# A change to a kernel

A Trainium2 kernel in Tile. Each change is traced through the code before it is run; then its result is given, and at the end why.

## The inputs

From the reference program:

~~~python
D_MODEL = 1024
BATCH = 1
SEQ = 256
DEPTH = 2
GRID_W = 64
CTX_LEN = 256
ROPE_THETA = 10000.0
NORM_EPS = 1e-6
LB_FLOOR = 1e-30
Q_BLOCK = 128
CHUNK = 64
DA_HEADS = 4
DA_QK_DIM = 64
DA_V_DIM = 2 * DA_QK_DIM
HG_HEADS = 4
HG_K_DIM = 64
HG_V_DIM = 64
GD_HEADS = 4
GD_K_DIM = 64
GD_V_DIM = 64
GD_CONV = 3
FFN_CONV = 3
D_FF = 2816
DA_QK_W = DA_HEADS * 2 * DA_QK_DIM
DA_V_W = DA_HEADS * DA_V_DIM
HG_K_W = HG_HEADS * HG_K_DIM
HG_V_W = HG_HEADS * HG_V_DIM
GD_K_W = GD_HEADS * GD_K_DIM
GD_V_W = GD_HEADS * GD_V_DIM
MIX_W = DA_V_W + HG_V_W + GD_V_W
IN_SPLIT = (DA_QK_W, DA_QK_W, DA_V_W, HG_K_W, HG_V_W, 2 * HG_K_W, HG_V_W,
            2 * GD_K_W + GD_V_W, 2 * GD_HEADS, 2 * GD_HEADS, GD_V_W)
IN_COLS = sum(IN_SPLIT)
F32 = jnp.float32
kernel_name = "hybrid_diffattn_hgrn2_gdn_convffn_dit"
_drawn_inputs = setup_inputs
def setup_inputs(seed: int = 0) -> dict:
    key = jax.random.key(seed)
    ks = jax.random.split(key, 24)
    def nrm(k, shape, s):
        return jax.random.normal(k, shape, F32) * s
    dt = jnp.exp(jax.random.uniform(ks[15], (DEPTH, 2, GD_HEADS), F32, math.log(1e-3), math.log(1e-1)))
    return {
        'x': nrm(ks[0], (BATCH, SEQ, D_MODEL), 1.0),
        'c': nrm(ks[1], (BATCH, D_MODEL), 1.0),
        'ctx': nrm(ks[2], (BATCH, CTX_LEN, D_MODEL), 1.0),
        'c_ctx': nrm(ks[3], (D_MODEL,), 1.0),
        'ada_w': nrm(ks[4], (DEPTH, D_MODEL, 6 * D_MODEL), 0.5 * D_MODEL ** -0.5),
        'ada_b': nrm(ks[5], (DEPTH, 6 * D_MODEL), 0.01),
        'norm_g': 1.0 + nrm(ks[6], (DEPTH, 4, D_MODEL), 0.02),
        'w_in': nrm(ks[7], (DEPTH, D_MODEL, IN_COLS), D_MODEL ** -0.5),
        'w_out': nrm(ks[8], (DEPTH, MIX_W, D_MODEL), MIX_W ** -0.5),
        'da_lambda': nrm(ks[9], (DEPTH, 4, DA_QK_DIM), 0.1),
        'da_subln_g': 1.0 + nrm(ks[10], (DEPTH, DA_V_DIM), 0.02),
        'hg_lb_logits': nrm(ks[11], (DEPTH, 2, HG_K_W), 0.1),
        'hg_norm_g': 1.0 + nrm(ks[12], (DEPTH, HG_V_DIM), 0.02),
        'gd_conv_w': nrm(ks[13], (DEPTH, GD_CONV, 2 * GD_K_W + GD_V_W), GD_CONV ** -0.5),
        'gd_a_log': jnp.log(jax.random.uniform(ks[14], (DEPTH, 2, GD_HEADS), F32, 1.0, 16.0)),
        'gd_dt_bias': dt + jnp.log(-jnp.expm1(-dt)),
        'gd_norm_g': 1.0 + nrm(ks[16], (DEPTH, GD_V_DIM), 0.02),
        'ffn_w_up': nrm(ks[17], (DEPTH, D_MODEL, 2 * D_FF), D_MODEL ** -0.5),
        'ffn_conv_w': nrm(ks[18], (DEPTH, FFN_CONV, 2 * D_FF), FFN_CONV ** -0.5),
        'ffn_conv_b': nrm(ks[19], (DEPTH, 2 * D_FF), 0.01),
        'ffn_w_down': nrm(ks[20], (DEPTH, D_FF, D_MODEL), D_FF ** -0.5),
    }
def setup_inputs(seed=0):
    import zlib
    import numpy as np
    out = dict(_drawn_inputs(seed))
    spreads = {}
    factors = {'norm_g': 2.873,
     'da_lambda': 4.228,
     'da_subln_g': 8.0,
     'hg_lb_logits': 8.0,
     'hg_norm_g': 8.0,
     'gd_norm_g': 8.0,
     'ffn_conv_b': 8.0}
    for name, (base, spread) in spreads.items():
        noise = np.random.default_rng([zlib.crc32(name.encode()), seed]).standard_normal(out[name].shape)
        drawn = base * np.exp(spread * noise) if base else spread * noise
        out[name] = jnp.asarray(drawn.astype(out[name].dtype))
    for name, factor in factors.items():
        out[name] = (out[name] * factor).astype(out[name].dtype)
    return out
~~~

## The kernel

This version passes the check below. Parts that the changes do not touch are left out, as marked.

~~~python
import itertools
import math
from contextlib import ExitStack
import numpy as np
import concourse.bacc as bacc
import concourse.bass as bass
import concourse.tile as tile
from concourse import mybir
from concourse.bass_utils import run_bass_kernel_spmd
F32 = mybir.dt.float32
F32R = mybir.dt.float32r
U32 = mybir.dt.uint32
# ... lines 13 to 15 left out
PSUM = bass.MemoryType.PSUM
P = 128
D = 1024
KT = 8
DEPTH = 2
NCTX = 256
NTOK = 512
# ... lines 23 to 30 left out
R2, RAW, WHI, WLO = 16, 4, 3, 2
W = ("raw", "whi", "wlo")
SPLIT = 4
BANKS = 'dh'
EDGE = (
    dict(mul=1, add=2, norm=4, lo=1, acc=1, dy=0, dx=0, wlo=2, nxt=0, fill=2, rate=5, hold=0),
    dict(mul=4, add=0, norm=3, lo=1, acc=1, dy=1, dx=0, wlo=2, nxt=0, fill=2, rate=36, hold=0),
    dict(mul=3, add=0, norm=3, lo=1, acc=0, dy=1, dx=8, wlo=2, nxt=2, fill=2, rate=5, hold=1),
    dict(mul=3, add=0, norm=3, lo=1, acc=0, dy=1, dx=0, wlo=2, nxt=0, fill=2, rate=5, hold=0),
)
RATE = ((103, 222, 32, 70, 10, 20), (90, 192, 89, 122, 3, 8))
# ... lines 42 to 45 left out
def in_columns():
# ... lines 47 to 55 left out
    for h2 in range(2):
        for kind in (ga, gb):
            for d in range(2):
                for hp in range(2):
                    ab.append(kind + d * 4 + hp * 2 + h2)
# ... lines 61 to 63 left out
for _name, _w in (("g", 32), ("adab", 48), ("subln", 1), ("lbl", 4), ("hgn", 1), ("gdn", 1),
# ... lines 65 to 70 left out
for _name, _w in (("ident", 128), ("ones", 128), ("sel", 2), ("sel8", 16), ("eps", 1), ("one", 1), ("bones", 128),
                  ("perm", 128), ("i64", 64), ("inc2", 128), ("ninc2", 128), ("pstr2", 128),
                  ("hgm", 6 * 64), ("cos", 256), ("sin", 256)):
# ... lines 74 to 76 left out
C_EARLY = C_OFF["bones"][0]
def constants():
# ... lines 79 to 83 left out
    put("ident", np.eye(P))
    put("ones", 1.0)
    same = (i[:, None] // 64) == (i[None] // 64)
    put("bones", same)
# ... lines 88 to 102 left out
    hg = []
    for lev in range(LEVELS):
        b = 1 << lev
        sib = (r // (2 * b)) == (j // (2 * b))
        rl, jl = (r // b) % 2 == 0, (j // b) % 2 == 0
        hg.append(sib & (rl != jl))
    put("hgm", np.concatenate(hg, 1))
    n_freq = 16
    freq = np.float32(10000.0) ** (-np.arange(n_freq, dtype=np.float32) / np.float32(n_freq))
# ... lines 112 to 115 left out
    put("eps", EPS)
    put("one", 1.0)
    put("sel", i[:, None] % 32 == np.arange(2)[None])
    put("sel8", i[:, None] % 16 == np.arange(16)[None])
    return c
TABLES = {"le": "natural_log_exp_and_others", "silu": "silu_and_others", "sig": "sigmoid_and_others"}
def order_of(d):
    return list(range(8)) if d == 0 else [3, 2, 1, 0, 7, 6, 5, 4]
class Kernel:
    def __init__(self, ctx, tc, I, out, dbg=None):
        self.tc, self.nc, self.I, self.out, self.dbg = tc, tc.nc, I, out, dbg
        self.table, self.table_ins, self.members, self.prev_members = None, None, [], []
        E = ctx.enter_context
# ... lines 129 to 143 stand in the diff
        t = self.pg(tag, name)
        return [t[:, :512], t[:, 512:]]
    def small(self, tag, w, bufs=2):
        return self.pool.tile([P, w], F32, tag=f"s{tag}", bufs=bufs, name=self.nm("s" + tag))
    def bank(self, p, name):
        return self.ps[p].tile([P, 512], F32, tag="b", name=self.nm(name))
    def dump(self, name, ap):
        if self.dbg is not None and name in self.dbg:
            self.nc.sync.dma_start(self.dbg[name], ap)
    def _dep(self, ins, names):
        x = getattr(ins, "ins", ins)
        for n in names:
            self.tc.add_manual_dep(
                x, n, mybir.DependencyInfo(mybir.DependencyClass.NoSync, mybir.DependencyReason.DATA), reason="table order")
        return x.name
    def tables(self, want):
# ... lines 160 to 162 left out
        names = list(self.members)
        if self.table_ins is not None:
            names.append(self.table_ins)
# ... lines 166 to 168 left out
    def act(self, out, in_, func, scale=1.0, bias=None, accum_out=None):
        want = {AF.Exp: "le", AF.Ln: "le", AF.Silu: "silu", AF.Sigmoid: "sig"}.get(func)
        kw = {}
        if bias is not None:
            kw["bias"] = bias
        if accum_out is not None:
            kw["accum_out"] = accum_out
        if want is not None:
            self.tables(want)
        ins = self.nc.scalar.activation(out, in_, func, scale=scale, **kw)
        if want is not None:
            self.members.append(self._dep(ins, [self.table_ins]))
# ... lines 181 to 193 left out
    def load_x(self, ly):
        self.x = []
        for k in range(KT):
            t = self.tmp("r2", "x")
            if ly == 0:
                self.nc.sync.dma_start(t, self.I["xT"][:, k, :])
            else:
                self.nc.sync.dma_start(t[:, NCTX:], self.xs[:, k, :])
            self.x.append(t)
    def C(self, name, a=0, b=None):
        o, w = C_OFF[name]
        return self.c[:, o + a:o + (w if b is None else b)]
    def V(self, ly, name, a=0, b=None):
        o, w = V_OFF[name]
        return self.v[ly][:, o + a:o + (w if b is None else b)]
    def load_raw(self, src, cols, tag="raw"):
        raw = self.pg(tag, "raw")
        self.nc.sync.dma_start(raw[:, :cols], src)
        return raw
    def wload(self, src, kg=8, m=128, pool=0, tags=W):
        nc = self.nc
        cols = kg * m
        raw = self.load_raw(src, cols, tags[0])
        hi = self.pg(tags[1], "whi", F32R)
        lo = self.pg(tags[2], "wlo", F32R)
        nc.scalar.copy(hi[:, :cols], raw[:, :cols])
        cut = (kg - pool) * m
        for e, a, b in ((nc.gpsimd, cut, cols), (nc.vector, 0, cut)):
            if a < b:
                e.tensor_sub(lo[:, a:b], raw[:, a:b], hi[:, a:b].bitcast(F32))
        view = lambda t: t[:, :cols].rearrange("p (k m) -> p k m", m=m)
        return view(hi), view(lo)
    def dense(self, ps, w, acts, lo, hi, order=None, first=True, last=True):
        nc = self.nc
        wh, wl = w
        ks = list(order or range(len(acts)))
        for k in ks:
            ah, al = acts[k][:, 0, lo:hi], acts[k][:, 1, lo:hi]
            nc.tensor.matmul(ps, wh[:, k, :], ah, start=first and k == ks[0], stop=False)
            nc.tensor.matmul(ps, wl[:, k, :], ah, start=False, stop=False)
            nc.tensor.matmul(ps, wh[:, k, :], al, start=False, stop=last and k == ks[-1])
# ... lines 235 to 245 left out
    def split_act(self, page, src, lo, hi, eng="v"):
# ... lines 247 to 251 left out
    def ada(self, ly, blocks, tags=("raw",), bank="d"):
        nc = self.nc
        mod = self.mod[ly]
# ... lines 255 to 267 left out
                nc.tensor.transpose(ps2[:, 128 * i:128 * i + 128], st[:, i * 128:(i + 1) * 128], self.C("ident"))
# ... lines 269 to 273 left out
    def ada_unit(self, u):
        nc = self.nc
        mod = self.mod[0]
        ps = self.bank("g", "ada")
# ... lines 278 to 315 left out
    def sumsq_mm(self, acc, src, a, b, last):
        if "ps" not in acc:
            acc["ps"] = self.bank("a", "ss")
            first = True
        else:
            first = False
        self.nc.tensor.matmul(acc["ps"][:, a:b], self.C("ones"), src[:, a:b], start=first, stop=last)
# ... lines 323 to 355 left out
    def norm_mod(self, ly, which, pages, k, r, a, b, e, A=None):
# ... lines 357 to 359 left out
        for s, c, d in self.streams(a):
            if c < b:
                B = self.ada_col(ly, 0 if which == 0 else 3, k, s)
                hi, lo = pages[k][:, 0, c:d], pages[k][:, 1, c:d]
# ... lines 364 to 369 left out
                    (nc.gpsimd if e["lo"] else nc.vector).tensor_sub(lo, t[:, c:d], hi.bitcast(F32))
# ... lines 371 to 397 left out
    def conv3(self, dst, ps, w3, bias):
# ... lines 399 to 405 left out
        pv = ps.rearrange("p (s t) -> p s t", s=n)
# ... lines 407 to 410 left out
        ps = self.bank("d", "in")
# ... lines 412 to 419 left out
    def proj_part(self, ly, idx, hT, a, b, dst, pool=0):
        w = self.wload(self.I["w_in"][ly, idx], 8, 128, pool or (EDGE[1]["nxt"] if b - a == 256 else 0))
        ps = self.bank("d", "in")
# ... lines 423 to 428 left out
    def head_end(self, o, gcol, gate, inv_n, ones, lo, p, tag, mtag):
        nc = self.nc
        sq = self.tmp(tag, "fsq")
        ps2 = self.bank(p, "fin")
        page = self.act_page(mtag, "mix")
        for s, a, b in self.streams(lo):
            nc.scalar.activation(sq[:, a:b], o[:, a:b], AF.Square)
            nc.tensor.matmul(ps2[:, a:b], ones, sq[:, a:b], start=True, stop=True)
        for s, a, b in self.streams(lo):
            self.act(sq[:, a:b], ps2[:, a:b], AF.Ln, scale=inv_n, bias=self.C("eps"))
            self.act(sq[:, a:b], sq[:, a:b], AF.Exp, scale=-0.5)
            nc.vector.scalar_tensor_tensor(o[:, a:b], o[:, a:b], gcol, sq[:, a:b], ALU.mult, ALU.mult)
            if gate is not None:
                nc.vector.tensor_mul(o[:, a:b], o[:, a:b], gate[:, a:b])
            self.split_act(page, o[:, a:b], a, b, "g")
        return page
    def bmm(self, pv, L, R, items):
        for n, c in enumerate(items):
            l, r = L(c), R(c)
            for h in (0, 64):
                self.nc.tensor.matmul(pv[h:h + 64, n], l[h:h + 64], r[h:h + 64], start=True, stop=True)
    def relay(self, p, dst, srcs):
        nc = self.nc
        ps = self.bank(p, "rel")
        n = 0
        for t, a, b in srcs:
            for c in range(a, b, 128):
                nc.tensor.transpose(ps[:, 128 * n:128 * n + 128], t[:, c:c + 128], self.C("ident"))
                n += 1
        pv = ps.rearrange("p (n e) -> p n e", e=128)
        dv = dst.rearrange("p (n two e) -> p n two e", two=2, e=64)
        for h in range(2):
            for q in range(2):
                o, i = dv[64 * h:64 * h + 64, :, q, :], pv[64 * q:64 * q + 64, :, 64 * h:64 * h + 64]
                if h == q:
                    nc.scalar.copy(o, i)
                else:
                    nc.vector.tensor_copy(o, i)
    def gdn_gates(self, ly, ab):
        nc = self.nc
        ps = self.bank("g", "abt")
        pv = ps[:, 0:64].rearrange("p (c j) -> p c j", j=8)
# ... lines 471 to 477 left out
        for hp in range(2):
            for d in range(2):
                j = d * 2 + hp
                src = lambda j: pv[:, :, j].rearrange("p (hf c) -> p hf c", hf=2)
# ... lines 482 to 495 left out
        for hp in range(2):
# ... lines 497 to 499 left out
        ps = self.bank("g", "gc")
        pg = ps[:, 0:64]
        lv = la.rearrange("p (q s c) -> p q s c", s=2, c=4)
        for s in range(2):
            po = pg[:, 16 * s:16 * s + 16].rearrange("p (q c) -> p q c", c=4)
            for h in (0, 64):
                nc.tensor.matmul(po[h:h + 64], self.C("inc2", 64 * s, 64 * s + 64)[h:h + 64], lv[h:h + 64, :, s, :], start=True, stop=True)
        nc.tensor.matmul(pg[:, 32:64], self.C("bones"), la, start=True, stop=True)
        gc = self.small("gc", 32)
        nc.vector.tensor_copy(gc.rearrange("p (q s c) -> p s q c", s=2, c=4), pg[:, 0:32].rearrange("p (s q c) -> p s q c", s=2, c=4))
        kd = self.small("kd", 32)
# ... lines 511 to 517 left out
    def gdn(self, ly, hp, G, kq, v, last, res):
# ... lines 519 to 522 left out
        hgm = self.C("hgm").rearrange("p (l t) -> p l t", t=64)
# ... lines 524 to 527 left out
            nc.tensor.matmul(ps[:, l:], self.C("bones"), sq[:, l:], start=True, stop=True)
# ... lines 529 to 533 left out
        for hf in range(2):
# ... lines 535 to 539 left out
            two = lambda ap: ap.unsqueeze(1).to_broadcast([P, 2, 4, 64])
# ... lines 541 to 546 left out
            nc.tensor.matmul(pb, self.C("bones"), E1, start=True, stop=True)
# ... lines 548 to 585 left out
            for lev in range(LEVELS):
                b = 1 << lev
                def joint(c0, c1, bit0):
                    ap = MT[:, 256 * bit0 + 64 * c0:256 * bit0 + 64 * c0 + 1]
                    return bass.AP(tensor=ap.tensor, offset=ap.offset,
                                   ap=[list(ap.ap[0]), [2 * b, (c1 - c0) * 32 // b], [b + (256 if bit0 == 0 else -256), 2], [1, b]])
                nb = lambda t: t.rearrange("p (n two b) -> p n two b", two=2, b=b)
                rt = self.tmp("g2", "rt")[:, 0:256]
                if lev:
                    ps = self.bank("g", "rt")
                    self.bmm(ck(ps), lambda c: Nv[:, c, :], lambda c: joint(c, c + 1, 0), range(4))
                    src = ps[:, 0:256]
                else:
                    src = mtx
# ... lines 600 to 608 left out
                ps2 = self.bank("g", "dT")
                self.bmm(ck(ps2), lambda c: ck(Mx)[:, c, :], lambda c: ck(rt)[:, c, :], range(4))
                nc.vector.tensor_tensor(joint(0, 4, 0), joint(0, 4, 0), nb(ps2[:, 0:256]), ALU.subtract)
                yield
            pF = self.pg("g", "gF")
            kt, R, U, Sst = pF[:, 0:512], pF[:, 512:1024], X, pC[:, 512:1024]
            def scaled(dst, src, n):
                nc.gpsimd.tensor_tensor(s4(dst), two(src), sel(n).rearrange("p (s c) -> p s c", s=2).unsqueeze(3).to_broadcast([P, 2, 4, 64]), ALU.mult)
            scaled(R, vtok, "beta")
            scaled(kt, ktok, "kd")
            yield
            rv, uv, kv, sv = ck(R), ck(U), ck(kt), ck(Sst)
            def pair(t, i):
                ap = t[:, 64 * (3 - i):64 * (3 - i) + 1]
                return bass.AP(tensor=ap.tensor, offset=ap.offset, ap=[list(ap.ap[0]), [64 + 128 * i, 2], [1, 64]])
            if carry is not None:
                nc.vector.tensor_copy(pair(Sst, 0), ck(carry))
            for i in range(4):
                js = (3 - i, 4 + i)
                if hf or i:
                    ps = self.bank("g", "ks")
                    pv = ck(ps)
                    self.bmm(pv, lambda j: kc[:, j % 4, :], lambda j: sv[:, j, :], js)
                    for s in range(2):
                        j = js[s]
                        nc.vector.scalar_tensor_tensor(rv[:, j, :], pv[:, s, :], sel("nbe")[:, j:j + 1], rv[:, j, :], ALU.mult, ALU.add)
                    yield
                ps = self.bank("g", "vn")
                self.bmm(ck(ps), lambda j: MTv[:, j, :], lambda j: rv[:, j, :], js)
                nc.scalar.copy(pair(U, i), ck(ps[:, 0:128]))
# ... lines 639 to 641 left out
                ps2 = self.bank("g", "kv")
                p2 = ck(ps2)
                self.bmm(p2, lambda j: kv[:, j, :], lambda j: uv[:, j, :], js)
                if i == 3:
                    carry = self.small("Scar", 128, 1)
                dst = pair(Sst, i + 1) if i < 3 else ck(carry)
                if hf == 0 and i == 0:
                    nc.vector.tensor_copy(dst, p2[:, 0:2])
                else:
                    for s in range(2):
                        nc.vector.scalar_tensor_tensor(dst[:, s], sv[:, js[s], :], gl[:, js[s]:js[s] + 1], p2[:, s, :], ALU.mult, ALU.add)
# ... lines 653 to 655 left out
            po = self.bank("g", "go")
            pv = ck(po)
            for c in range(4):
                items = []
                for s in (1, 0):
                    j = 4 * s + c
                    items.append((uv[:, j, :], SC[:, j, :]))
                    if hf or (c if s == 1 else 3 - c):
                        items.append((sv[:, j, :], qe[:, j, :]))
                for n, (l, r) in enumerate(items):
                    for h in (0, 64):
                        nc.tensor.matmul(pv[h:h + 64, c, :], l[h:h + 64], r[h:h + 64], start=n == 0, stop=n == len(items) - 1)
            if o is None:
                o = self.tmp("r2", "go")
                res[hp] = o
            nc.scalar.copy(o[:, 256 * hf:256 * hf + 256], po[:, 0:256])
            yield
    def hgrn_lb(self):
        nc = self.nc
        l = [self.V(i, "lbl") for i in range(DEPTH)]
# ... lines 676 to 685 left out
        self.lbs = []
        for ly in range(DEPTH):
            lb = self.cp.tile([P, 4], F32, name=f"lb{ly}")
            om = self.cp.tile([P, 4], F32, name=f"om{ly}")
            fl = self.cp.tile([P, 4], F32, name=f"fl{ly}")
            if ly == 0:
                nc.vector.tensor_sub(lb, e0, e0)
            else:
                nc.vector.tensor_add(lb, e0, e1)
                nc.vector.tensor_sub(lb, lb, e0)
            nc.vector.tensor_scalar(om, lb, -1.0, 1.0, ALU.mult, ALU.add)
            nc.vector.tensor_scalar(fl, lb, 1e-30, None, ALU.max)
            self.lbs.append((om, fl))
# ... lines 699 to 806 stand in the diff
        lt = self.tmp("d2", "lam")
        nc.sync.dma_start(lt[:, :256], self.I["lam"][ly])
        l = lt[:, :256].rearrange("p (a b d) -> p a b d", a=2, b=2)
        pr = lt[:, 256:384].rearrange("p (a d) -> p a d", a=2)
        nc.vector.tensor_tensor(pr, l[:, :, 0, :], l[:, :, 1, :], ALU.mult)
        s = self.small("ls", 2)
        nc.vector.reduce_sum(s, pr, axis=AX.X)
        self.act(s, s, AF.Exp)
        nl = self.cp.tile([P, 1], F32, name=f"nlam{ly}")
        nc.vector.tensor_sub(nl, s[:, 1:2], s[:, 0:1])
        nc.vector.tensor_scalar(nl, nl, -lam_init, None, ALU.add)
        gs = self.cp.tile([P, 1], F32, name=f"subg{ly}")
        nc.vector.tensor_scalar(gs, self.V(ly, "subln"), 1.0 - lam_init, None, ALU.mult)
        return nl, gs
    def da_values(self, dv):
        ps = self.bank("a", "vt")
        for tt in range(4):
            self.nc.tensor.transpose(ps[:, 128 * tt:128 * tt + 128], dv[:, 128 * tt:128 * tt + 128], self.C("ident"))
        vt = self.tmp("vt", "vt")
        self.nc.scalar.copy(vt, ps)
        return vt
    def rope(self, t):
        nc = self.nc
        t = t[:, NCTX:]
        ps = self.bank("a", "rope")
        nc.tensor.matmul(ps[:, :256], self.C("perm"), t, start=True, stop=True)
        r = self.tmp("d2", "rope")[:, :256]
        nc.vector.tensor_tensor(r, ps[:, :256], self.C("sin"), ALU.mult)
        nc.vector.tensor_tensor(t, t, self.C("cos"), ALU.mult)
        nc.vector.tensor_tensor(t, t, r, ALU.add)
    def da(self, ly, h, q, k, vt, nl, gs, last, res):
        nc = self.nc
        lo = NCTX if last else 0
        o = self.tmp("r2", "do")
        for s, a, b in self.streams(lo):
            nk = 2 if s == 0 else 4
            wts = []
            for qt in range(2):
                e, rc = [], []
                for m in range(2):
                    ps = self.bank("a", "sc")
# ... lines 848 to 851 left out
                    nc.vector.tensor_scalar(mx, mx, -0.125, None, ALU.mult)
                    em = self.tmp("d2", "em")[:, :128 * nk]
# ... lines 854 to 856 left out
                    e.append(em)
                    rc.append(sm)
                nc.vector.tensor_tensor(rc[1], rc[1], nl, ALU.mult)
                nc.vector.tensor_scalar(e[0], e[0], rc[0], None, ALU.mult)
                nc.vector.scalar_tensor_tensor(e[0], e[1], rc[1], e[0], ALU.mult, ALU.add)
                yield
                pt = self.bank("a", "wt")
                for kk in range(nk):
                    nc.tensor.transpose(pt[:, 128 * kk:128 * kk + 128], e[0][:, 128 * kk:128 * kk + 128], self.C("ident"))
                wt = self.tmp("r2", "wt")
                nc.scalar.copy(wt[:, :128 * nk], pt[:, :128 * nk])
                wts.append(wt)
                yield
            po = self.bank("a", "do")
            for qt in range(2):
                for kk in range(nk):
                    nc.tensor.matmul(po[:, 128 * qt:128 * qt + 128], vt[:, 128 * kk:128 * kk + 128], wts[qt][:, 128 * kk:128 * kk + 128],
                                     start=kk == 0, stop=kk == nk - 1)
            nc.scalar.copy(o[:, a:b], po[:, :256])
            yield
        res[h] = self.head_end(o, gs, None, 1.0 / 128, self.C("ones"), lo, "a", "r2", "qk")
        yield
    def weave(self, *lists, until=None, fill=0):
        gens = [[g, n, 0.0] for g, n in lists]
        stop = lists[until][0] if until is not None else None
        if fill and self.fill is not None:
            gens.append([self.fill, fill, 0.0])
        while any(x[0] is not self.fill for x in gens):
            x = min(gens, key=lambda x: x[2])
# ... lines 886 to 888 left out
            except StopIteration:
                gens.remove(x)
                if x[0] is self.fill:
                    self.fill = None
                if x[0] is stop:
                    return
    def drain(self):
        if self.fill is not None:
            self.weave((self.fill, 1))
            self.fill = None
    def mixers(self, ly, hT, last, pending):
        nc = self.nc
        rate = RATE[ly]
        qlo = NCTX if last else 0
        ab = self.tmp("r2", "ab")
        kq = [self.pg("kq", "kq").rearrange("p (s t) -> p s t", s=2) for hp in range(2)]
        gv = [self.tmp("r2", "gv") for hp in range(2)]
        gg, hg, hq = [[None] * 2 for i in range(3)]
        hf = [None] * 4
        R = {}
        tiles = []
        for hp in range(2):
            tiles += [(GD_K + hp, kq[hp][:, 0, :]), (GD_Q + hp, kq[hp][:, 1, :]), (GD_V + hp, gv[hp])]
        late = [(base + i, (l, i)) for base, l, n in ((HG_F, hf, 4), (HG_Q, hq, 2), (HG_G, hg, 2), (GD_G, gg, 2)) for i in range(n)]
        def part(idx, dst, a, b, pool=0):
            if a >= qlo or idx // 2 not in (GD_Q // 2, GD_G // 2, HG_Q // 2, HG_G // 2):
                if isinstance(dst, tuple):
                    l, i = dst
                    if l[i] is None:
                        l[i] = self.tmp("r2", "raw")
                    dst = l[i]
                yield from self.proj_part(ly, idx, hT, a, b, dst, pool)
        def finish(idx, dst, ps, a, b):
            if idx < GD_G:
                self.conv3(dst[:, a:b], ps[:, a:b], [self.V(ly, "cw", 3 * idx + j, 3 * idx + j + 1) for j in range(3)], None)
            else:
                self.evac(idx, dst[:, a:b], ps[:, a:b])
        def ab_proj(a, b):
            raw = self.load_raw(self.I["w_ab"][ly], 128).rearrange("p (k j) -> p k j", j=16)[:, 0:KT]
            w = self.pg("g", "wab", F32R)[:, :256].rearrange("p (k s j) -> p k s j", s=2, j=16)
            nc.scalar.copy(w[:, :, 0, :], raw)
            nc.vector.tensor_sub(w[:, :, 1, :], raw, w[:, :, 0, :].bitcast(F32))
            ps = self.bank("g", "ab")
# ... lines 932 to 935 left out
            nc.scalar.copy(ab[0:32, a:b], ps[0:32, a:b])
        def head(a, b, more):
            ab_proj(a, b)
            yield
            for n, (idx, dst) in enumerate(tiles + more):
                yield from part(idx, dst, a, b)
        def first():
            todo = list(zip(tiles, "ddaahh"))
            tags = [("raw", "qk", "fk")] * 4 + [("raw", "qk", "whi"), ("raw", "whi", "wlo")]
            run = []
            for v in range(KT + AHEAD):
                if v < KT:
                    pending.ada(v)
                    for (idx, dst), p in todo[TPU * v:TPU * v + TPU]:
                        w = self.wload(self.I["w_in"][ly, idx], tags=tags[len(run)])
                        run.append([idx, dst, self.bank(p, "in"), w, 0])
# ... lines 952 to 954 left out
                for x in run if u > 0 else ():
                    idx, dst, ps, w, done = x
                    self.dense(ps, w, hT, 0, NTOK, range(done, u), first=done == 0, last=u == KT)
                    x[4] = u
            ab_proj(0, NTOK)
            for idx, dst, ps, w, _ in run:
                finish(idx, dst, ps, 0, NTOK)
            yield
        def tail():
            for n, (idx, dst) in enumerate(late):
                yield from part(idx, dst, NCTX if last and n < 4 else qlo if n >= 4 else 0, NTOK, 8 if n < TPOOL and not last else 0)
        if last:
            self.weave((head(0, NCTX, late[:4]), EDGE[1]["rate"]), (pending, 16))
            self.weave((head(NCTX, NTOK, []), 1))
        else:
            self.weave((first(), 1))
        for idx, dst in tiles:
            l = qlo if idx // 2 == GD_Q // 2 else 0
            self.act(dst[:, l:], dst[:, l:], AF.Silu)
        G = self.gdn_gates(ly, ab)
        nl, gs = self.da_lambda(ly)
        mix = {}
        def gd():
            for hp in range(2):
                go = {}
                yield from self.gdn(ly, hp, G, kq[hp], gv[hp], last, go)
                mix[6 + hp] = self.head_end(go[hp], self.V(ly, "gdn"), gg[hp], 1.0 / 64, self.C("bones"), qlo, "g", "r2", "g")
                yield
        gd = gd()
        self.weave((tail(), 30), (gd, rate[5]), until=0)
        for t in hq + hg + gg:
            self.act(t[:, qlo:], t[:, qlo:], AF.Silu)
        FK = self.hgrn_gates(ly, hf)
        vts = {}
        def in_proj():
            seq = [("hi", HG_I, i, 0) for i in range(2)]
            for i in range(4):
                seq += [("dk", DA_K, i, 0), ("dv", DA_V, i, 0), ("dq", DA_Q, i, qlo)]
            for n, base, i, lo in seq:
                if n == "dk":
                    page = self.pg("qk", "qk")
                t = {"dk": lambda: page[:, :512], "dq": lambda: page[:, 512:]}.get(n, lambda: self.tmp("r2", "raw"))()
                yield from self.proj_copy(ly, base + i, hT, lo, t)
                if n in ("dk", "dq"):
                    self.rope(t)
# ... lines 1000 to 1016 stand in the diff
        return [mix[i] for i in range(8)]
    def ada_gen(self, blocks, bank="d", tags=("raw",)):
        for ly, j in blocks:
            self.ada(ly, [j], tags, bank)
            yield
    def out_proj(self, ly, mix, ss, a, b):
        for m in range(KT):
            e = EDGE[2 * ly]
            w = self.wload(self.I["w_out"][ly, m], pool=e["wlo"])
            ps = self.bank(BANKS[m % 2] if a and not ly else "d", "op")
            self.dense(ps[:, a:b], w, mix, a, b, ORDER)
            self.nc.scalar.activation(self.ys[m][:, a:b], ps[:, a:b], AF.Copy, scale=self.ada_gate(ly, 0)[:, m, a // 256:a // 256 + 1])
            self.sumsq_add(ss, "hv", m, ps[:, a:b], a, b, e["dy"], e["acc"])
            yield
    def sub_end(self, ly, which, ss, s, a, b, pages):
        e = EDGE[2 * ly + which]
        yield from self.residual(ly, which, self.ys, ss, s, a, b, e)
        if pages is not None:
            yield from self.norm_all(ly + which, 1 - which, pages, a, b, e)
    def sub_layer(self, ly, which, lo, work, pages):
        chain = None
        for s, a, b in self.streams(lo):
            ss = {}
            gens = [(work(ss, a, b), KT)]
            if chain is not None:
                gens.append((chain, 16))
            self.weave(*gens, fill=EDGE[2 * ly + which]["fill"] if chain is not None else 0)
            chain = self.sub_end(ly, which, ss, s, a, b, pages)
        return chain
    def ffn_up(self, ly, f, half, hT, a, b, u):
        ft = half * 22 + f
        w = self.wload(self.I["w_up"][ly, ft], pool=EDGE[2 * ly]["nxt"] if b - a == 256 else 0)
        ps = self.bank(BANKS[half], "up")
        self.dense(ps[:, a:b], w, hT, a, b)
        self.conv3(u[:, a:b], ps[:, a:b], [self.V(ly, "fw", 3 * ft + j, 3 * ft + j + 1) for j in range(3)],
                   self.V(ly, "fb", ft, ft + 1))
    def ffn_gate(self, us, lo):
# ... lines 1054 to 1056 left out
        self.split_act(page, us[0][:, lo:], lo, NTOK, "g")
        return page
    def ffn(self, ly, hT, lo, pending):
        nc = self.nc
        ys = None
        if lo:
            self.weave((pending, 16), fill=EDGE[2 * ly]["fill"])
            self.drain()
        gates = []
        def up_to(n):
            while len(gates) < n:
                us = self.halves("qk", "u")
                for half in range(2):
                    self.ffn_up(ly, len(gates), half, hT, lo, NTOK, us[half])
                gates.append(self.ffn_gate(us, lo))
        if lo == 0:
            us = [self.halves("qk", "u") for i in range(SPLIT)]
            def part(a, b):
                for i in range(SPLIT):
                    for half in range(2):
                        self.ffn_up(ly, i, half, hT, a, b, us[i][half])
                        yield
            self.weave((part(0, NCTX), EDGE[0]["rate"]), (pending, 16), fill=EDGE[2 * ly]["fill"])
            self.weave((part(NCTX, NTOK), 8), fill=EDGE[2 * ly]["fill"])
            self.drain()
            gates += [self.ffn_gate(u, lo) for u in us]
        for gi, (f0, fn) in enumerate(GROUPS):
            up_to(min(22, f0 + fn + 1))
            gT = gates[f0:f0 + fn]
            if ys is None:
                ys = self.ys = [self.tmp("r2", "yf") for m in range(KT)]
            def down(ss, a, b):
                for m in range(KT):
                    e = EDGE[2 * ly + 1]
                    tags = ("raw", "qk", "qk") if gi == 2 and a == lo and m in (2, 3) else W
                    w = self.wload(self.I[f"w_down{gi}"][ly, m], fn, pool=e["wlo"] if b - a == 256 else 0, tags=tags)
                    ps = self.bank(BANKS[m % 2], "dn")
# ... lines 1094 to 1096 left out
                    else:
                        nc.vector.tensor_tensor(ys[m][:, a:b], ys[m][:, a:b], ps[:, a:b], ALU.add)
                    if ss is not None:
                        self.sumsq_add(ss, "hv", m, ys[m][:, a:b], a, b, e["dy"], e["acc"])
                    yield
            if gi < len(GROUPS) - 1:
                self.weave((down(None, lo, NTOK), 1))
# ... lines 1104 to 1106 left out
    def run(self):
# ... lines 1108 to 1110 left out
        r = self.norm_x(0, NTOK, EDGE[0])
        hT = self.new_pages()
        self.mod = [self.cp.tile([P, 48, 2], F32, name=f"mod{ly}") for ly in range(DEPTH)]
        class Start:
            def ada(_, u):
# ... lines 1116 to 1120 left out
            def norm(_, u):
                self.norm_mod(0, 0, hT, u, r, 0, NTOK, EDGE[0], self.sc0)
        pending = Start()
        for ly in range(DEPTH):
            last = ly == DEPTH - 1
            lo = NCTX if last else 0
            if ly:
                pending = self.spill(pending)
            mix = self.mixers(ly, hT, last, pending)
            self.load_x(ly)
            for i, p in enumerate(mix):
                self.dump(f"mix{i}_{ly}", p.bitcast(F32))
            hT = self.new_pages()
            self.ys = [self.tmp("r2", "y") for m in range(KT)]
            pending = self.sub_layer(ly, 0, lo, lambda ss, a, b: self.out_proj(ly, mix, ss, a, b), hT)
            hT, pending = self.ffn(ly, hT, lo, pending)
        for k, _ in enumerate(pending):
            nc.sync.dma_start(self.out[:, k, :], self.x[k][:, NCTX:])
    def spill(self, chain):
        for n, _ in enumerate(chain):
            if n < KT:
                self.nc.sync.dma_start(self.xs[:, n, :], self.x[n][:, NCTX:])
            yield
def pack(inp):
    f = lambda a: np.ascontiguousarray(np.asarray(a, dtype=np.float32))
# ... lines 1146 to 1148 left out
    A["xT"] = f(tok.reshape(NTOK, KT, P).transpose(2, 1, 0))
# ... lines 1150 to 1161 left out
    for gi, (f0, fn) in enumerate(GROUPS):
# ... lines 1163 to 1172 left out
    for ly in range(DEPTH):
# ... lines 1174 to 1177 left out
        put(ly, "hgn", np.tile(np.asarray(inp["hg_norm_g"][ly]), 2)[:, None])
        put(ly, "gdn", np.tile(np.asarray(inp["gd_norm_g"][ly]), 2)[:, None])
        put(ly, "cw", np.asarray(inp["gd_conv_w"][ly]).reshape(3, 6, P).transpose(2, 1, 0).reshape(P, 18))
        put(ly, "fw", np.asarray(inp["ffn_conv_w"][ly]).reshape(3, 44, P).transpose(2, 1, 0).reshape(P, 132))
        put(ly, "fb", cols(inp["ffn_conv_b"][ly]))
        for name, src in (("alog", "gd_a_log"), ("dt", "gd_dt_bias")):
            a = np.asarray(inp[src][ly]).reshape(2, 2, 2)
            put(ly, name, np.concatenate([np.broadcast_to(a[:, :, h2].reshape(1, 4), (64, 4)) for h2 in range(2)], 0))
    A["vec"] = v
    A["lam"] = f(np.broadcast_to(f(inp["da_lambda"]).reshape(DEPTH, 1, 256), (DEPTH, P, 256)))
    return A
def build(nc, tc, I, out, dbg=None):
    with ExitStack() as ctx:
# ... lines 1191 to 1197 stand in the diff
        build(nc, tc, I, out)
    r = run_bass_kernel_spmd(nc, [arrays], core_ids=[0])
    y = r.results[0]["outT"]
    return np.ascontiguousarray(np.transpose(y, (2, 1, 0))).reshape(1, 256, D)
~~~

## The check

Each version is built for the chip and then run in the instruction-level simulator with its race detector on. The run must end, and the outputs must be finite and agree with the reference within bounds. A version can fail by a data race, a semaphore race, a deadlock, NaN or inf, wrong values, a read of memory that it has not written, or a refusal by the build. The simulator fills memory that was never written with NaN and refuses most reads of bytes that still belong to an earlier tile. Tile gives a tile its slot at its first write; tiles of one tag take their slots in the order in which the code first writes them, while other ready work may be reordered; a deadlock over slots is found when the kernel is built.

## Change 1, to the kernel above

~~~diff
--- before.py
+++ after.py
@@ -129,15 +129,26 @@
         self.cp = E(tc.tile_pool(name="cp", bufs=1))
         self.pool = E(tc.tile_pool(name="pool", bufs=1))
         self.ps = {n: E(tc.tile_pool(name=f"ps{n}", bufs=b, space=PSUM)) for n, b in (("d", 2), ("a", 2), ("g", 2), ("h", 2))}
-        self.BUFS = {"h": 8, "g": 5, "fk": 4, "qk": 5, "kq": 2, "r2": R2, "d2": 3, "g2": 3, "h2": 4, "hv": 2, "vt": 2, "raw": RAW, "whi": WHI, "wlo": WLO}
+        self.BUFS = {"h": 8, "g": 5, "fk": 2, "qk": 5, "kq": 2, "r2": R2, "d2": 3, "g2": 3, "h2": 5, "hv": 2, "vt": 2, "hq": 1, "ht": 1, "raw": RAW, "whi": WHI, "wlo": WLO}
         self.uid = 0
         self.ring = itertools.cycle(["g"] * 5 + ["kq"] * 2 + ["fk"] * 4)
-        self.memo, self.mod, self.fill = {}, {}, None
+        self.memo, self.mod, self.fill, self.fk_half = {}, {}, None, None
     def nm(self, s):
         self.uid += 1
         return f"{s}_{self.uid}"
     def pg(self, tag, name, dtype=F32):
+        if tag == "fk":
+            return self.fk_page(name, dtype)
         return self.pool.tile([P, 1024], dtype, tag=tag, bufs=self.BUFS[tag], name=self.nm(name))
+    def pg2(self, tag, name, dtype=F32, w=2048):
+        return self.pool.tile([P, w], dtype, tag=tag, bufs=self.BUFS[tag], name=self.nm(name))
+    def fk_page(self, name, dtype=F32):
+        if self.fk_half is None:
+            t = self.pg2("fk", name, dtype)
+            self.fk_half = t[:, 1024:]
+            return t[:, :1024]
+        t, self.fk_half = self.fk_half, None
+        return t
     def tmp(self, tag, name):
         return self.pool.tile([P, 512], F32, tag=tag, bufs=self.BUFS[tag], name=self.nm(name))
     def halves(self, tag, name):
@@ -699,108 +710,155 @@
     def hgrn_gates(self, ly, z):
         nc = self.nc
         om, fl = self.lbs[ly]
-        out = []
+        F2 = self.pg2("fk", "F2").rearrange("p (s t) -> p s t", s=2)
+        K2 = self.pg2("fk", "K2").rearrange("p (s t) -> p s t", s=2)
         for hp in range(2):
-            F2 = self.pg("fk", "F2").rearrange("p (s t) -> p s t", s=2)
-            K2 = self.pg("fk", "K2").rearrange("p (s t) -> p s t", s=2)
             for d in range(2):
                 j = d * 2 + hp
-                fs, ks = F2[:, 1 - d, :], K2[:, d, :]
+                fs, ks = (t[:, i, 512 * hp:512 * hp + 512] for t, i in ((F2, 1 - d), (K2, d)))
                 self.act(fs, z[j], AF.Sigmoid)
                 self.act(ks, z[j], AF.Sigmoid, scale=-1.0)
                 nc.vector.tensor_scalar(fs, fs, om[:, j:j + 1], fl[:, j:j + 1], ALU.mult, ALU.add)
                 nc.vector.tensor_scalar(ks, ks, om[:, j:j + 1], None, ALU.mult)
-            out.append((F2, K2))
-        return out
-    def hgrn(self, ly, hp, FK, hi, q, gate, last, res):
-        nc = self.nc
-        w0 = 4 if last else 0
-        lo = 64 * w0
-        nt = NTOK - lo
-        wk = lambda t: t.rearrange("p (w t) -> p w t", t=64)
+        return F2, K2
+    def flip(self, dst, src):
+        banks = [self.bank("h", "flip") for i in range(2)]
+        for i in range(2):
+            for n in range(4):
+                self.nc.tensor.transpose(banks[i][:, 128 * n:128 * n + 128], src[i][:, 128 * n:128 * n + 128], self.C("ident"))
+        self.nc.scalar.copy(dst[0], banks[0])
+        self.nc.vector.tensor_copy(dst[1], banks[1])
+    def hgrn(self, ly, FK, hi, q, gate, last, res):
+        nc = self.nc
+        n0 = 2 if last else 0
+        W = 2 * NTOK
+        segs = [(NCTX, NTOK), (NTOK + NCTX, W)] if last else [(0, W)]
         F2, K2 = FK
-        vt = self.tmp("hv", "hvt")
-        self.relay("h", vt, [(hi, 0, NTOK)])
-        vt = wk(vt)
+        vt = [self.tmp("hv", "hvt") for hp in range(2)]
+        self.flip(vt, hi)
         yield
         hgm = self.C("hgm").rearrange("p (l t) -> p l t", t=64)
-        Q2 = self.pg("h", "Q2").rearrange("p (s t) -> p s t", s=2)
-        kd = self.tmp("h2", "kd")
-        nc.gpsimd.tensor_add(kd[:, lo:], K2[:, 0, lo:], K2[:, 1, lo:])
-        nc.vector.tensor_tensor(Q2[:, :, lo:], F2[:, :, lo:], q[:, lo:].unsqueeze(1).to_broadcast([P, 2, nt]), ALU.mult)
-        T2 = self.pg("h", "T2")
-        Tl = [F2]
-        off = 0
-        for lev in range(1, 7):
-            n = 512 >> lev
-            t = T2[:, off:off + 2 * n].rearrange("p (s t) -> p s t", s=2)
-            off += 2 * n
-            pv = Tl[-1].rearrange("p s (n two) -> p s n two", two=2)
-            nc.vector.tensor_mul(t, pv[:, :, :, 0], pv[:, :, :, 1])
-            Tl.append(t)
-        Stot = self.tmp("h2", "Stot")
+        Q2 = self.pg2("hq", "Q2").rearrange("p (s t) -> p s t", s=2)
+        lo = NCTX if last else 0
+        kd = []
+        for hp in range(2):
+            a, b = NTOK * hp + lo, NTOK * hp + NTOK
+            t = self.tmp("h2", "kd")
+            nc.gpsimd.tensor_add(t[:, lo:], K2[:, 0, a:b], K2[:, 1, a:b])
+            nc.vector.tensor_tensor(Q2[:, :, a:b], F2[:, :, a:b], q[hp][:, lo:].unsqueeze(1).to_broadcast([P, 2, b - a]), ALU.mult)
+            kd.append(t)
+        T1 = self.pg2("ht", "T1", w=1056)
+        Fp = F2.rearrange("p s t -> p (s t)")
+        half = lambda t: t.rearrange("p (s t) -> p s t", s=2)
+        Tl = [F2, half(T1[:, 0:1024]), half(Fp[:, 0:512]), half(Fp[:, 512:768]), half(Fp[:, 768:896]), half(Fp[:, 896:960]),
+              half(T1[:, 1024:1056])]
+        def fold(lev):
+            pv = Tl[lev - 1].rearrange("p s (n two) -> p s n two", two=2)
+            nc.vector.tensor_mul(Tl[lev], pv[:, :, :, 0], pv[:, :, :, 1])
+        fold(1)
+        Stot = [self.tmp("h2", "Stot") for h in range(2)]
+        win = lambda t: t.rearrange("p (a n t) -> p a n t", a=2, t=64)
         def scores(kk, qq):
-            ps = self.bank("h", "hs")
-            self.bmm(wk(ps)[:, w0:], kk, qq, range(w0, 8))
+            ps = [self.bank("h", "hs") for h in range(2)]
+            for hp in range(2):
+                for n in range(n0, 4):
+                    for u in range(2):
+                        l, r = kk[hp][:, 128 * n + 64 * u:128 * n + 64 * u + 64], qq(hp, 128 * n + 64 * u)
+                        for h in range(2):
+                            g = slice(64 * h, 64 * h + 64)
+                            nc.tensor.matmul(win(ps[h])[64 * u:64 * u + 64, hp, n, :], l[g], r[g], start=True, stop=True)
             return ps
-        ps = scores(lambda w: kd[:, 64 * w:64 * w + 64], lambda w: q[:, 64 * w:64 * w + 64])
-        nc.scalar.copy(Stot[:, lo:], ps[:, lo:])
+        ps = scores(kd, lambda hp, t: q[hp][:, t:t + 64])
+        for h in range(2):
+            e = nc.scalar.copy if h else nc.vector.tensor_copy
+            e(win(Stot[h])[:, :, n0:], win(ps[h])[:, :, n0:])
         yield
         for lev in range(LEVELS):
             b = 1 << lev
-            nb = 512 // b
+            nb = W // b
             def joint(t, a, e):
                 ap = t[:, 0, a:e]
                 return bass.AP(tensor=ap.tensor, offset=ap.offset,
-                               ap=[list(ap.ap[0]), [2 * b, (e - a) // (2 * b)], [512 + b, 2], [1, b]])
-            kj = self.tmp("h2", "kj")
-            nc.scalar.copy(kj[:, lo:].rearrange("p (n two b) -> p n two b", two=2, b=b), joint(K2, lo, NTOK))
-            ps = scores(lambda w: kj[:, 64 * w:64 * w + 64], lambda w: joint(Q2, 64 * w, 64 * w + 64))
-            nc.vector.copy_predicated(
-                wk(Stot[:, lo:]), hgm[:, lev, :].unsqueeze(1).to_broadcast([P, 8 - w0, 64]).bitcast(U32), wk(ps[:, lo:]))
+                               ap=[list(ap.ap[0]), [2 * b, (e - a) // (2 * b)], [W + b, 2], [1, b]])
+            kj = [self.tmp("h2", "kj") for hp in range(2)]
+            for hp in range(2):
+                nc.scalar.copy(kj[hp][:, lo:].rearrange("p (n two b) -> p n two b", two=2, b=b),
+                               joint(K2, NTOK * hp + lo, NTOK * hp + NTOK))
+            ps = scores(kj, lambda hp, t: joint(Q2, NTOK * hp + t, NTOK * hp + t + 64))
+            for h in range(2):
+                for hp in ((0, 1) if last else (slice(0, 2),)):
+                    w = lambda t: (win(t)[:, hp, n0:, :] if last else t.rearrange("p (w t) -> p w t", t=64))
+                    nc.vector.copy_predicated(
+                        w(Stot[h]), hgm[:, lev, :].unsqueeze(1).to_broadcast([P, 2 if last else 8, 64]).bitcast(U32), w(ps[h]))
             T = Tl[lev]
-            def tot(a, first):
+            def tot(a, e, first):
                 s0, i0, step = (0, 2 * (a // (2 * b)) + 1, nb - 1) if first else (1, 2 * (a // (2 * b)) + 1, -nb - 1)
                 ap = T[:, s0, i0:i0 + 1]
                 return bass.AP(tensor=ap.tensor, offset=ap.offset,
-                               ap=[list(ap.ap[0]), [2, (NTOK - a) // (2 * b)], [step, 2], [0, b]])
-            nc.vector.tensor_tensor(joint(Q2, lo, NTOK), joint(Q2, lo, NTOK), tot(lo, True), ALU.mult)
-            nc.gpsimd.tensor_tensor(joint(K2, 0, NTOK), joint(K2, 0, NTOK), tot(0, False), ALU.mult)
-            yield
+                               ap=[list(ap.ap[0]), [2, (e - a) // (2 * b)], [step, 2], [0, b]])
+            for a, e in segs:
+                nc.vector.tensor_tensor(joint(Q2, a, e), joint(Q2, a, e), tot(a, e, True), ALU.mult)
+            for a in (0, NTOK):
+                nc.gpsimd.tensor_tensor(joint(K2, a, a + NTOK), joint(K2, a, a + NTOK), tot(a, a + NTOK, False), ALU.mult)
+            if lev:
+                fold(lev + 1)
+            yield
+            if not lev:
+                fold(2)
         Tw = Tl[6]
-        Sv = self.pg("h", "hst").rearrange("p (d w e) -> p d w e", d=2, e=64)
-        kt = self.pg("h", "hkt").rearrange("p (d w e) -> p d w e", d=2, e=64)
+        Sv = Fp.rearrange("p (d w e) -> p d w e", d=2, e=64)
         for d in range(2):
-            self.relay("h", kt[:, d].rearrange("p w e -> p (w e)"), [(K2[:, d, :], 0, NTOK)])
+            K2d = [K2[:, d, 0:512], K2[:, d, 512:1024]]
+            self.flip(K2d, K2d)
             yield
             order = order_of(d)
-            ps = self.bank("h", "hu")
-            pv = wk(ps)
-            self.bmm(pv, lambda w: kt[:, d, w, :], lambda w: vt[:, w, :], range(8))
+            ps = [self.bank("h", "hu") for u in range(2)]
+            for hp in range(2):
+                for n in range(4):
+                    for u in range(2):
+                        g = slice(64 * u, 64 * u + 64)
+                        for h in range(2):
+                            c = slice(128 * n + 64 * h, 128 * n + 64 * h + 64)
+                            nc.tensor.matmul(win(ps[u])[64 * h:64 * h + 64, hp, n, :], K2d[hp][g, c], vt[hp][g, c], start=True, stop=True)
             for i in range(7):
                 w, nx = order[i], order[i + 1]
+                pv = win(ps[w % 2])[:, :, w // 2, :]
                 if i == 0:
-                    nc.vector.tensor_copy(Sv[:, d, nx, :], pv[:, w, :])
+                    nc.vector.tensor_copy(Sv[:, d].rearrange("p (a w) e -> p a w e", a=2)[:, :, nx, :], pv)
                 else:
-                    nc.vector.scalar_tensor_tensor(Sv[:, d, nx, :], Sv[:, d, w, :], Tw[:, 1 - d, w:w + 1], pv[:, w, :], ALU.mult, ALU.add)
-            yield
-        po = self.bank("h", "ho")
-        pv = wk(po)
-        sv = wk(Stot)
-        for w in range(w0, 8):
-            items = [(vt[:, w, :], sv[:, w, :])]
-            if w != 0:
-                items.append((Sv[:, 0, w, :], Q2[:, 1, 64 * w:64 * w + 64]))
-            if w != 3:
-                items.append((Sv[:, 1, w, :], Q2[:, 0, 64 * w:64 * w + 64]))
-            for n, (l, r) in enumerate(items):
-                for h in (0, 64):
-                    nc.tensor.matmul(pv[h:h + 64, w, :], l[h:h + 64], r[h:h + 64], start=n == 0, stop=n == len(items) - 1)
-        o = self.tmp("h2", "ho")
-        nc.scalar.copy(o[:, lo:], po[:, lo:])
+                    for hp in range(2):
+                        nc.vector.scalar_tensor_tensor(Sv[:, d, 8 * hp + nx, :], Sv[:, d, 8 * hp + w, :],
+                                                       Tw[:, 1 - d, 8 * hp + w:8 * hp + w + 1], pv[:, hp, :], ALU.mult, ALU.add)
+            yield
+        o = [self.tmp("h2", "ho") for hp in range(2)]
+        ov = lambda hp, u: o[hp].rearrange("p (n u t) -> p n u t", u=2, t=64)[:, n0:, u, :]
+        po = [self.bank("h", "ho") for u in range(2)]
+        for hp in range(2):
+            for n in range(n0, 4):
+                for u in range(2):
+                    g = slice(64 * u, 64 * u + 64)
+                    for h in range(2):
+                        c = slice(128 * n + 64 * h, 128 * n + 64 * h + 64)
+                        nc.tensor.matmul(win(po[u])[64 * h:64 * h + 64, hp, n, :], vt[hp][g, c], win(Stot[h])[g, hp, n, :],
+                                         start=True, stop=True)
+        for hp in range(2):
+            for u in range(2):
+                (nc.scalar.copy if u else nc.vector.tensor_copy)(ov(hp, u), win(po[u])[:, hp, n0:, :])
         yield
-        res[4 + hp] = self.head_end(o, self.V(ly, "hgn"), gate, 1.0 / 64, self.C("bones"), lo, "h", "h2", "fk")
+        po = [self.bank("h", "hi") for hp in range(2)]
+        for hp in range(2):
+            for w in range(2 * n0, 8):
+                items = [s for s, skip in ((1, 0), (0, 3)) if w != skip]
+                for i, s in enumerate(items):
+                    for h in range(2):
+                        g = slice(64 * h, 64 * h + 64)
+                        nc.tensor.matmul(po[hp][g, 64 * w:64 * w + 64], Sv[g, 1 - s, 8 * hp + w, :],
+                                         Q2[g, s, 512 * hp + 64 * w:512 * hp + 64 * w + 64], start=i == 0, stop=i == len(items) - 1)
+            nc.vector.tensor_tensor(o[hp][:, lo:], o[hp][:, lo:], po[hp][:, lo:], ALU.add)
         yield
+        for hp in range(2):
+            res[4 + hp] = self.head_end(o[hp], self.V(ly, "hgn"), gate[hp], 1.0 / 64, self.C("bones"), lo, "h", "h2", "fk")
+            yield
     def da_lambda(self, ly):
         nc = self.nc
         lam_init = 0.8 - 0.6 * math.exp(-0.3 * ly)
@@ -1000,17 +1058,16 @@
                 elif n == "dv":
                     vts[i] = self.da_values(t)
                 R[n, i] = t
-            R["done"] = True
-        def hgr(hp):
-            while "done" not in R:
+        def hgr():
+            while ("hi", 1) not in R:
                 yield
-            yield from self.hgrn(ly, hp, FK[hp], R["hi", hp], hq[hp], hg[hp], last, mix)
+            yield from self.hgrn(ly, FK, [R["hi", i] for i in range(2)], hq, hg, last, mix)
         def att():
             for h in range(4):
                 while ("dq", h) not in R:
                     yield
                 yield from self.da(ly, h, R["dq", h], R["dk", h], vts[h], nl, gs, last, mix)
-        gens = [(in_proj(), rate[0]), (gd, rate[1]), (hgr(0), rate[2]), (hgr(1), rate[2] - 1), (att(), rate[3])]
+        gens = [(in_proj(), rate[0]), (gd, rate[1]), (hgr(), rate[2]), (att(), rate[3])]
         gens.append((self.ada_gen([(ly, j) for j in ADA[ly]]), rate[4]))
         self.weave(*gens)
         self.fill = self.ada_gen([(l, j) for l in range(DEPTH) for j in FILL[ly][l]], "g", ("kq",))
@@ -1191,7 +1248,7 @@
         Kernel(ctx, tc, I, out, dbg).run()
 def kernel(**inputs):
     arrays = pack(inputs)
-    nc = bacc.Bacc("TRN2", target_bir_lowering=False, num_devices=1)
+    nc = bacc.Bacc("TRN2", target_bir_lowering=False, num_devices=1, dynamic_dma_scratch_size=1024)
     I = {n: nc.dram_tensor(n, a.shape, mybir.dt.from_np(a.dtype), kind="ExternalInput").ap() for n, a in arrays.items()}
     out = nc.dram_tensor("outT", (P, KT, 256), F32, kind="ExternalOutput").ap()
     with tile.TileContext(nc) as tc:
~~~

### Trace

1. The hunks in order.
- `__init__`: `fk` goes from 4 to 2 slots, `h2` from 4 to 5, new tags `hq` and `ht` have one slot each. `pg2` gives [128, 2048] pages and `fk_page` hands them out in halves.
- `hgrn_gates`: one `F2` and one `K2` of shape [128, 2, 1024], with head pair `hp` in columns `512*hp`.
- `flip`: new; two `h` banks, eight transposes, one copy on ScalarE and one on VectorE.
- `hgrn`: both head pairs in one generator. It touches `hv`, `hq`, `ht`, `h2`, `fk` and the PSUM pool `h` (2 banks). The fold levels and `Sv` now alias `F2`.
- `mixers`: a single `hgr()` that starts once `("hi", 1)` is in `R`.
- `kernel`: `dynamic_dma_scratch_size=1024`.

2. SBUF space. `fk` is 2 × 8 KiB against 4 × 4 KiB, unchanged. Growth: `h2` 2048 B, `hq` 8192 B, `ht` 1056 × 4 = 4224 B, together 14464 B per partition. The Trainium skill, "SBUF — State Buffer", gives the descriptor scratch as 16 KiB, so a size of 1024 would free 15360 B, a margin of 896 B. That scratch serves DMAs issued from GpSimd; every printed `dma_start` is on `nc.sync`. The `cp` tiles are left out, so the total cannot be formed.

3. Does `fk_half` keep its parity and dtype? `first()` has five entries of `tags` but only the first four name `fk`: four F32R halves, two pages. In `hgrn`, `head_end(..., "fk")` runs twice: one page. The uses through `self.ring` are left out. A tile is released after all its accessors, so the halves share one lifetime.

4. Slots of `fk`. `F2` and `K2` take both slots. The mix page is first written in `head_end(0)`, after the last `K2` read (the `hu` matmuls of d=1), which depends on nothing in that page. The slot frees in time. `F2` lives until the `hi` matmuls, also earlier.

5. Slots of `h2` (5). The writes in order: `kd0, kd1, Stot0, Stot1`, then `kj0` as the fifth. `kj1` needs a free slot: `kd0` and `kd1` are last read by the first `scores`. At each later level `kj0, kj1` wait only for the matmuls of the previous level. At the end `Stot0, Stot1, o0, o1` and one `fsq` make five. `hv` holds both `vt` tiles until the `ho` matmuls; its other printed users (`sumsq_add`) come after the mixers.

6. PSUM pool `h`. Every stage before `head_end` takes two banks and drains both before the next pair. In `hu`, the chain reads `ps[w % 2]` and needs no third bank. For `hi`, `po[0]` needs only `Sv`, `Q2` and `o[0]`. No cycle forms.

7. Row tiles. The Trainium skill, "PSUM — Partial Sum Buffer", says different row tiles must not write one bank together, while column tiles may. In `scores` the operand rows are `64*h` and the bank is `ps[h]`. In `hu` and `ho` the rows are `64*u` and the bank is `ps[u]` or `po[u]`. Each bank therefore sees one row tile. In `hi`, rows 0–63 write partitions 0–63 and rows 64–127 write partitions 64–127 of `po[hp]`, which are disjoint quadrants, the unit in which that page places collisions. Each group finishes before the next `start=True` in its quadrants: w=0 has the items `[0]`, w=3 has `[1]`, w=5 has `[1, 0]`.

8. The fold aliasing. `Fp` is `F2` flattened, so `Fp[0:960]` lies in s=0. `fold(1)` writes `T1`. `Tl[2]` is `Fp[0:512]` and is written by `fold(2)`, which comes after level 0's `tot` reads of `F2` and after the `Q2` product. Those are the last reads of `F2`, and Tile orders the overwrite behind them. At lev=1, `if lev: fold(lev + 1)` repeats `fold(2)` with the same result. At lev=2, `fold(3)` reads [0:512] and writes [512:768]. The last, `fold(6)` at lev=5, reads [896:960] and writes `T1[1024:1056]`. The widths per half are 512, 256, 128, 64, 32, 16, equal to `W >> lev`. `Sv` overwrites `Fp` only after the loop, and `Tw` sits in `T1`.

9. The hand-built patterns. `joint` now steps `W + b` to reach s=1, whose offset is W = 1024. At lev=5, a=0, e=1024: 16 blocks, last element 960 + 1056 + 31 = 2047, inside the row. `tot(…, True)` at lev=0: i0=1, second element 1 + 1023 = 1024, which is s=1 block 0; the last is 1023 + 1023 = 2046. `tot(512, 1024, False)` at lev=5: nb=32, i0=17, offset 49, step −33 gives 16, which is s=0 block 16. The stride between halves of `Tl[lev]` equals `nb` in each slice of step 8.

10. Layout of the scores. The bank `ps[h]` holds, on partitions `64*u + s`, the scores of head h for window `2n + u`, with the query token along the columns. `flip` leaves `vt[hp]` with tokens of block n on partitions and channels in columns `128n + 64h`. So `vt[hp][g, c]` is [tokens of window 2n+u, channels of head h], and `Stot[h][g, hp, n, :]` starts on the same partitions. The output lands on partitions `64*h`, and `ov(hp, u)` maps it to token `128n + 64u + t`. The mask `hgm` was applied to both partition halves before, once per head, and the window-local index there is still the partition modulo 64.

11. The in-place `flip(K2d, K2d)`. Four transposes read `src[i]` before the copy writes `dst[i]`, since the copy reads their bank. For d=0 only s=0 is overwritten, and the last `joint(K2, …)` update precedes it. The two copies read different banks.

12. The state chain. Window w is `ps[w % 2]`, n = `w // 2`. For d=0, i=0: w=0, nx=1, both head pairs are copied. For i=6: w=6, nx=7. For d=1: 3→2 first, 5→4 last. The slots `8*hp` (d=0) and `8*hp + 3` (d=1) are never set as states, and the `skip` pairs leave them out: s=1 reads `Sv[0]` except at w=0, s=0 reads `Sv[1]` except at w=3. `Tw[:, 1-d, 8*hp + w]` indexes 16 columns. All inputs start at partition 0, with one PSUM tensor input at most.

13. The last layer: lo=256, n0=2. `Q2`, `kd`, `kj`, `Stot` and `o` are written on the upper 256 tokens of each pair. Reads use n = 2, 3, w = 4..7, and `segs` = (256, 512), (768, 1024). `copy_predicated` takes [128, 2, 64] views against a mask of count 2. No unwritten column is read.

14. The earlier start of `hgr`. `R["hi", 1]` is set after `proj_copy` has been traced, and `hq`, `hg` and `FK` precede the weave. The changed interleaving alters where `hgrn` stands among the `r2` writes, and those users are partly left out.

15. No printed line yields a fault. What remains is unseen: the SBUF margin, the ring's `fk` halves and the `r2` order, each a possible refusal or deadlock at build. The riskiest new access is `fold(2)` writing into `F2`, closed by `if not lev: fold(2)` standing after the level-0 `tot` reads. The version is expected to pass.

Verdict before the run: it passes the check (chance of passing: 66 in 100).

### Result

The version passed the check.

## Why change 1 passed

A near version failed with a data race:

~~~text
PsumBankConflict: PSUM bank conflict (core 0): PE WRITE(ho_599_3558) and the earlier PE WRITE(ho_599_3558) both use PSUM bank 6, partitions 64-95, and nothing orders them: the earlier instruction is PE instruction #1970 and engine PE is only synchronized with PE instructions through #1960. PSUM collision: two Tensor Engine matmuls from different row tiles (stationary operands at SBUF partitions 0 and 64, tiling mode 64x64) write the same PSUM bank quadrant (partitions 64-127 and 64-127) without ordering. The PE array runs different row tiles of one tiling mode concurrently; on trn2 this is NRT error 1004 (PSUM_COLLISION) at 4 or more fp32 columns per matmul and silently wrong sums at 1-2 col [cut]
~~~

From that version to this one:

~~~diff
--- before.py
+++ after.py
@@ -831,8 +831,9 @@
                                                        Tw[:, 1 - d, 8 * hp + w:8 * hp + w + 1], pv[:, hp, :], ALU.mult, ALU.add)
             yield
+        o = [self.tmp("h2", "ho") for hp in range(2)]
+        ov = lambda hp, u: o[hp].rearrange("p (n u t) -> p n u t", u=2, t=64)[:, n0:, u, :]
         po = [self.bank("h", "ho") for u in range(2)]
         for hp in range(2):
             for n in range(n0, 4):
-                ws = [2 * n + u for u in range(2)]
                 for u in range(2):
                     g = slice(64 * u, 64 * u + 64)
@@ -840,18 +841,19 @@
                         c = slice(128 * n + 64 * h, 128 * n + 64 * h + 64)
                         nc.tensor.matmul(win(po[u])[64 * h:64 * h + 64, hp, n, :], vt[hp][g, c], win(Stot[h])[g, hp, n, :],
-                                         start=True, stop=False)
-                items = [[(u, w, 1 - i) for i, skip in ((0, 0), (1, 3)) if w != skip] for u, w in enumerate(ws)]
-                for u in range(2):
-                    for i, (_, w, s) in enumerate(items[u]):
-                        for h in range(2):
-                            g = slice(64 * h, 64 * h + 64)
-                            nc.tensor.matmul(win(po[u])[g, hp, n, :], Sv[g, 1 - s, 8 * hp + w, :],
-                                             Q2[g, s, 512 * hp + 64 * w:512 * hp + 64 * w + 64],
-                                             start=False, stop=i == len(items[u]) - 1)
-        o = [self.tmp("h2", "ho") for hp in range(2)]
+                                         start=True, stop=True)
         for hp in range(2):
             for u in range(2):
-                (nc.scalar.copy if u else nc.vector.tensor_copy)(
-                    o[hp].rearrange("p (n u t) -> p n u t", u=2, t=64)[:, n0:, u, :], win(po[u])[:, hp, n0:, :])
+                (nc.scalar.copy if u else nc.vector.tensor_copy)(ov(hp, u), win(po[u])[:, hp, n0:, :])
+        yield
+        po = [self.bank("h", "hi") for hp in range(2)]
+        for hp in range(2):
+            for w in range(2 * n0, 8):
+                items = [s for s, skip in ((1, 0), (0, 3)) if w != skip]
+                for i, s in enumerate(items):
+                    for h in range(2):
+                        g = slice(64 * h, 64 * h + 64)
+                        nc.tensor.matmul(po[hp][g, 64 * w:64 * w + 64], Sv[g, 1 - s, 8 * hp + w, :],
+                                         Q2[g, s, 512 * hp + 64 * w:512 * hp + 64 * w + 64], start=i == 0, stop=i == len(items) - 1)
+            nc.vector.tensor_tensor(o[hp][:, lo:], o[hp][:, lo:], po[hp][:, lo:], ALU.add)
         yield
         for hp in range(2):
~~~

The place most likely to break is the output stage of `hgrn`, where two sums with different operand rows meet. The within-window matmuls take `vt[hp][g, c]` from rows `64*u`; the state matmuls take `Sv[g, 1 - s, 8 * hp + w, :]` from rows `64*h`.

The near version accumulated both into `po[u]`. In `po[0]`, partitions 64–127 received a matmul with stationary rows at 0 (`vt`, h=1, `stop=False`), then one with rows at 64 (`Sv`, h=1); `po[1]` had the mirror case on partitions 0–63. The first matches the message: an `ho` tile, stationary partitions 0 and 64, output 64–127. The message gives only ids (#1970), so it does not name which `vt` and `Sv` matmuls met or in which order, but in the printed loop only these two kinds write that quadrant from rows 0 and 64.

The rule comes from the message, which counts per bank quadrant. The Trainium skill, "PSUM — Partial Sum Buffer", measures this collision per bank × quadrant too, but also quotes AWS forbidding different row tiles the same bank altogether, which is wider than the message.

This version takes the state matmuls out of `po[u]`, which then sees rows `64*u` only; each `ho` matmul now stands alone with `start=True, stop=True`. The state terms move to `self.bank("h", "hi")`, where `po[hp][g, ...]` ties output partitions to operand rows, and `ALU.add` joins the sums. The `hi` banks still take two row tiles in disjoint quadrants, like `bmm` in the passing kernel; on a chip, not run.

The trace in hindsight. Step 7 decided it: it matched rows `64*u` to `po[u]` and showed the `hi` row tiles landing in disjoint quadrants, the split the near version lacked.

Step 3 is false in "`first()` has five entries of `tags`": four repeated plus two make six. The count of four `fk` halves stands.

The numbers of steps 2, 8 and 9 recount correctly (14464, 896, 2047, 2046, 16). Step 15 ranked `fold(2)` riskiest; the near run points to the `ho` banks instead.

Steps 2, 3, 5 and 14 rested on left-out lines, and step 2 guessed the meaning of `dynamic_dma_scratch_size`. The pass settles their doubts for the build and simulator: SBUF margin, `fk` halves, `r2` order.

To carry over. When a relayout puts windows on partitions for one matmul term and heads on partitions for another, list for each PSUM bank and quadrant the start partition of every stationary operand that writes it. Terms from different row tiles of one tiling mode must not accumulate into the same bank quadrant without ordering.
